# A change to a kernel

A Trainium2 kernel in Tile for eight cores. Each change is traced through the code before it is run; then its result is given, and at the end why.

## The inputs

From the reference program:

~~~python
D_MODEL = 2048
BATCH = 1
SEQ = 512
DEPTH = 1
MEM_LEN = 256
ROPE_THETA = 500000.0
EPS = 1e-6
Q_BLOCK = 128
NEG = -1e30
NSA_HEADS = 16
NSA_KV_HEADS = 4
NSA_HPG = NSA_HEADS // NSA_KV_HEADS
NSA_DK = 96
NSA_DV = 64
NSA_ROT = NSA_DK // 4
CMP_BLOCK = 32
CMP_STRIDE = 16
SEL_BLOCK = 64
SEL_TOPK = 16
WINDOW = 512
MLA_HEADS = 16
MLA_NOPE = 64
MLA_ROPE = 32
MLA_DV = 64
MLA_Q_RANK = 512
MLA_KV_RANK = 256
XA_HEADS = 4
XA_DIM = 128
D_FF = 4 * D_MODEL
SPLITS = (NSA_HEADS * NSA_DK,
          NSA_KV_HEADS * NSA_DK, NSA_KV_HEADS * NSA_DV,
          NSA_KV_HEADS * NSA_DK, NSA_KV_HEADS * NSA_DV,
          NSA_KV_HEADS * NSA_DK, NSA_KV_HEADS * NSA_DV,
          NSA_HEADS * 3,
          MLA_Q_RANK, MLA_KV_RANK, MLA_ROPE,
          D_MODEL, D_MODEL)
D_IN = (NSA_HEADS * NSA_DK + 3 * NSA_KV_HEADS * (NSA_DK + NSA_DV) + NSA_HEADS * 3
        + MLA_Q_RANK + MLA_KV_RANK + MLA_ROPE + 2 * D_MODEL)
kernel_name = 'hybrid_nsa_mla_gated_block'
~~~

The reference program's inputs, by name, type and shape, before any split over the cores:

~~~text
x: bfloat16 [1, 512, 2048]
mem: bfloat16 [1, 256, 2048]
g_mix: bfloat16 [1, 2048]
w_in: bfloat16 [1, 2048, 8400]
cmp_pos_k: bfloat16 [1, 32, 96]
cmp_w1_k: bfloat16 [1, 3072, 96]
cmp_w2_k: bfloat16 [1, 96, 96]
cmp_pos_v: bfloat16 [1, 32, 64]
cmp_w1_v: bfloat16 [1, 2048, 64]
cmp_w2_v: bfloat16 [1, 64, 64]
mla_g_q: bfloat16 [1, 512]
mla_w_uq: bfloat16 [1, 512, 1536]
mla_g_kv: bfloat16 [1, 256]
mla_w_uk: bfloat16 [1, 256, 1024]
mla_w_uv: bfloat16 [1, 256, 1024]
w_o_nsa: bfloat16 [1, 1024, 2048]
w_o_mla: bfloat16 [1, 1024, 2048]
w_out: bfloat16 [1, 2048, 2048]
g_xattn: bfloat16 [1, 2048]
g_mem: bfloat16 [1, 2048]
xa_wq: bfloat16 [1, 2048, 512]
xa_wkv: bfloat16 [1, 2048, 1024]
xa_wo: bfloat16 [1, 512, 2048]
g_mlp: bfloat16 [1, 2048]
w_ff1: bfloat16 [1, 2048, 8192]
w_ff2: bfloat16 [1, 8192, 2048]
g_final: bfloat16 [2048]
~~~

## The kernel

This version passes the check below. Parts that the changes do not touch are left out, as marked.

~~~python
import numpy as np
import ml_dtypes
import concourse.bass as bass
from concourse import mybir
BF = mybir.dt.bfloat16
HF = mybir.dt.float16
F32 = mybir.dt.float32
AF = mybir.ActivationFunctionType
ALU = mybir.AluOpType
AX = mybir.AxisListType
C8 = ("core_a", "core_b", "hbm")
EPS = 1e-6
NEG = -1e30
D = 2048
def input_shard_spec():
    return {
# ... lines 17 to 19 left out
        "xa_wq": (None, C8, None),
        "xa_wo": (None, None, C8),
# ... lines 22 to 25 left out
        "w_ff2": (None, C8, None),
# ... lines 27 to 29 left out
def _tables():
    p = np.arange(128)
    bf = []
    ident = np.eye(128, dtype=np.float32)
# ... lines 34 to 36 left out
    for tt in range(4):
# ... lines 38 to 46 left out
    bf = np.concatenate([ident, mask, cmask.reshape(128, 124), w, sel8, ones], 1)
    def rope(dim):
# ... lines 49 to 51 left out
        cc = np.concatenate([c, c], 1).reshape(4, 128, dim).transpose(1, 0, 2)
        ss = np.concatenate([-s, s], 1).reshape(4, 128, dim).transpose(1, 0, 2)
        return cc.reshape(128, -1), ss.reshape(128, -1)
# ... lines 55 to 60 left out
def kernel(tc, ins, outs):
    nc = tc.nc
    V, S, T, SY = nc.vector, nc.scalar, nc.tensor, nc.sync
    out = outs[0]
    pid = nc.partition_id()
    grp = pid // 2
    bft, ft = _tables()
    bfd = nc.inline_tensor(bft, name="ctab_bf")
    fd = nc.inline_tensor(ft, name="ctab_f")
    from contextlib import ExitStack
# ... lines 71 to 86 stand in the diff
            n = 1
            for d in shape:
                n *= d
            e = 2 if dt == F32 else 1
            v = t[0:p, off // 2:off // 2 + n * e]
            if dt != HF:
                v = v.bitcast(dt)
            if len(shape) > 1:
                names = [f"a{i}" for i in range(len(shape))]
                v = v.rearrange("p (" + " ".join(names) + ") -> p " + " ".join(names), **dict(zip(names, shape)))
            return v
        o_all = [P_.tile([128, 8, 2, 256], HF, name=f"oall{h}") for h in range(2)]
        mx_all = [P_.tile([128, 8, 2, 256], HF, name=f"mxall{h}") for h in range(2)]
        h2_all = [P_.tile([128, 8, 516], BF, name=f"h2all{h}") for h in range(2)]
        rs_rcv = [P_.tile([128, 2, 256], BF, name=f"rsrcv{h}") for h in range(2)]
        of = [t[:].rearrange("p a b c -> p (a b c)") for t in o_all]
        mf = [t[:].rearrange("p a b c -> p (a b c)") for t in mx_all]
        hf = [t[:].rearrange("p a b -> p (a b)") for t in h2_all]
        kv_all = [f[:, 0:3840].bitcast(HF).rearrange("p (t r c) -> p t r c", t=2, r=8) for f in hf]
        cg_all = [f[:, 0:3392].bitcast(F32).rearrange("p (t r c) -> p t r c", t=2, r=8) for f in mf]
        q_rcv = [f[:, 0:2064].bitcast(F32).rearrange("p (r c) -> p r c", r=8) for f in of]
        ox_all = [f[:, 2064:3088].rearrange("p (r c) -> p r c", r=8) for f in of]
        oxs = [f[:, 3604:3732] for f in of]
# ... lines 110 to 120 stand in the diff
        xh = sub(R1, 0, [16, 512])
        wg = sub(R1, 16 * KB, [16, 512], BF)
        memT = sub(R1, 0, [16, 256])
# ... lines 124 to 132 stand in the diff
            for d in shape:
                n *= d
# ... lines 135 to 144 stand in the diff
        u = r2([768], F32)
# ... lines 146 to 152 stand in the diff
        mask = cb[:, 128:256]
        cmask = cb[:, 256:380].rearrange("p (t n) -> p t n", t=4)
        wsel = cb[:, 380:620]
        sel8 = cb[0:8, 620:748]
        ones1 = cb[:, 748:749]
# ... lines 158 to 160 left out
        sbt = cf[:, 320:448].rearrange("p (t c) -> p t c", t=4)
        valid = cf[:, 448:449]
        gsum = cf[:, 449:577]
        identh = P_.tile([128, 128], HF, name="identh")
        sg = P_.tile([128, 4, 512], HF, name="sg")
# ... lines 166 to 181 stand in the diff
        gfin = P_.tile([8, 256], BF, name="gfin")
        r2s = P_.tile([128, 4], F32, name="r2s")
        gT = P_.tile([128, 48], F32, name="gT")
        rp = P_.tile([128, 4], F32, name="rp")
        E1s = ExitStack()
        E1 = E1s.enter_context(tc.sbuf_pool(name="early", bufs=1))
        E2 = E1s.enter_context(tc.sbuf_pool(name="early2", bufs=2))
        x = ins["x"][0]
# ... lines 190 to 195 stand in the diff
        w_uk = E1.tile([128, 2, 128], BF, name="w_uk")
        w_uv = E1.tile([128, 2, 128], BF, name="w_uv")
        w2k = E1.tile([96, 96], BF, name="w2k")
        w2v = E1.tile([64, 64], BF, name="w2v")
        pk = E1.tile([32, 96], BF, name="pk")
        pv = E1.tile([32, 64], BF, name="pv")
        xo = E1.tile([128, 4, 256], BF, name="xo")
        ld = SY.dma_start
        def load_x(tt):
            ld(out=xt[tt], in_=x[tt * 128:(tt + 1) * 128, :])
# ... lines 206 to 208 left out
        ld(out=cb[:], in_=bfd[:])
        ld(out=g42[0:16, :], in_=rows(ins["g_mix"][0]))
        load_x(1)
        ld(out=a1a[:, :, 0:240], in_=wcols(pid * 240 + 1536, 240))
        ld(out=a1a[:, :, 240:346], in_=wcols(pid * 106 + 3456, 106))
        load_x(2)
        load_x(3)
        ld(out=g42[16:32, :], in_=rows(ins["g_mem"][0]))
        ld(out=g42[32:34, :], in_=rows(ins["g_xattn"][0]))
        ld(out=g42[34:36, :], in_=rows(ins["g_mlp"][0]))
        ld(out=a1q, in_=wcols(pid * 192, 192))
        ld(out=cf[:], in_=fd[:])
        ld(out=gB[:, 0:512], in_=ins["mla_g_q"][:, :].to_broadcast([128, 512]))
        ld(out=gB[:, 512:768], in_=ins["mla_g_kv"][:, :].to_broadcast([128, 256]))
        ld(out=w_uq[:], in_=ins["mla_w_uq"][0].rearrange("(k p) c -> p k c", p=128))
        ld(out=w_uk[:], in_=ins["mla_w_uk"][0].rearrange("(k p) c -> p k c", p=128))
        ld(out=w_uv[:], in_=ins["mla_w_uv"][0].rearrange("(k p) c -> p k c", p=128))
        ld(out=pk[:], in_=ins["cmp_pos_k"][0])
        ld(out=pv[:], in_=ins["cmp_pos_v"][0])
        ld(out=w2k[:], in_=ins["cmp_w2_k"][0])
        ld(out=w2v[:], in_=ins["cmp_w2_v"][0])
# ... lines 230 to 241 stand in the diff
            cc.wait_inc(s, 16, acquire=[acq])
        V.tensor_copy(identh[:], ident)
        onesf = E1.tile([128, 128], F32, name="onesf")
        V.memset(onesf[:], 1.0)
        rb = E1.tile([128, 512], F32, name="rb")
        tp = tps(BF)
        T.transpose(tp[:, 0:16], g42[0:16, :], ident[0:16, 0:16])
        V.tensor_copy(gT[:, 0:16], tp[:, 0:16])
# ... lines 250 to 263 left out
        def rms_rows(t, n, junk):
            ss = SM.tile([128, 1], F32, tag="ss", name="ss")
            S.activation(junk, t.bitcast(BF), AF.Square, accum_out=ss[:])
            r = SM.tile([128, 1], F32, tag="rs", name="rs")
            V.tensor_scalar(r[:], ss[:], n * EPS, None, ALU.add)
            rsqrt(r[:], 1)
            return r
# ... lines 271 to 278 stand in the diff
                V.tensor_tensor(dst[:, b * 8:b * 8 + nv, col0:col0 + 128], tv[:, 0:nv, :],
                                gT[:, gcol + b * 8:gcol + b * 8 + nv].unsqueeze(2).to_broadcast([128, nv, 128]), ALU.mult)
                for k in range(nv, 8):
                    S.activation(dst[:, b * 8 + k, col0:col0 + 128], tv[:, k, :], AF.Identity,
                                 scale=gT[:, gcol + b * 8 + k:gcol + b * 8 + k + 1])
        def rope(x3, c3, s3, half, shape):
            ta = E2.tile(shape, F32, tag="ropea", name="ropea")
            tb = E2.tile(shape, F32, tag="ropeb", name="ropeb")
            V.tensor_tensor(ta[:], x3, c3, ALU.mult)
            V.tensor_tensor(tb[:, :, :, 0:half], x3[:, :, :, half:2 * half], s3[:, :, :, 0:half], ALU.mult)
            V.tensor_tensor(tb[:, :, :, half:2 * half], x3[:, :, :, 0:half], s3[:, :, :, half:2 * half], ALU.mult)
# ... lines 290 to 296 stand in the diff
            p2 = SM.tile([128, 1], F32, tag="p2", name="p2")
            V.tensor_scalar(p2[:].bitcast(I32), r[:].bitcast(I32), 23, 23, ALU.arith_shift_right, ALU.arith_shift_left)
            V.tensor_scalar(xt[tt], xt[tt], p2[:], None, ALU.mult)
            ip = SM.tile([128, 1], F32, tag="ip2", name="ip2")
            V.tensor_scalar(ip[:].bitcast(I32), p2[:].bitcast(I32), -1.0, float(0x7F000000), ALU.mult, ALU.add)
            V.tensor_scalar(rp[:, tt:tt + 1], r[:], ip[:], None, ALU.mult)
        def x_stage(h):
# ... lines 304 to 306 left out
            for b in range(4):
                tp = tps(BF)
                tv = tp[:].rearrange("p (k t c) -> p k t c", k=4, t=2)
                for t in range(2):
                    for k in range(4):
                        T.transpose(tv[:, k, t, :], xt[2 * h + t][:, (b * 4 + k) * 128:(b * 4 + k + 1) * 128], ident)
                for k in range(4):
                    kk_ = b * 4 + k
                    gk = gT[:, kk_:kk_ + 1]
                    S.activation(xh[:, kk_, hs], tp[:, k * 256:(k + 1) * 256], AF.Identity, scale=gk)
                    V.scalar_tensor_tensor(xl[:, kk_, hs], tp[:, k * 256:(k + 1) * 256], gk, xh[:, kk_, hs], ALU.mult, ALU.subtract)
# ... lines 318 to 324 stand in the diff
                S.activation(cgs[h][:, t, :], ps[:, 240:346], AF.Identity, scale=rp[:, tt:tt + 1])
                V.tensor_scalar(kvs[h][:, t, :], ps[:, 0:240], rp[:, tt:tt + 1], None, ALU.mult)
            send(cg_all[h], cgs[h], cg_all[h], repeat="R p t c -> S p t R c")
# ... lines 328 to 337 stand in the diff
                V.tensor_scalar(qn[:, t], ps[:, 0:192].rearrange("p (h c) -> p h c", h=2), rp[:, tt:tt + 1], SC, ALU.mult, ALU.mult)
# ... lines 339 to 347 stand in the diff
                    T.transpose(tv[:, hh, t, :], qn16[:, t, hh, :], identh[:])
            S.copy(qT[:, :, h * 256:(h + 1) * 256], tp[0:96, 0:512].rearrange("p (h c) -> p h c", h=2))
        kT = E1.tile([96, 2, 512], HF, name="kT")
        vv = E1.tile([128, 4, 3, 64], HF, name="vv")
        vm = E1.tile([128, 4, 128], HF, name="vm")
        kp = E1.tile([96, 2, 512], HF, name="kp")
        vp = E1.tile([64, 2, 512], HF, name="vp")
        gsg = E1.tile([128, 4, 2, 3], F32, name="gsg")
        posT = E1.tile([96, 64], F32, name="posT")
        kccT = E1.tile([96, 31], HF, name="kccT")
        vcc = [E1.tile([16, 64], HF, name=f"vcc{h}") for h in range(2)]
        def mla_prep(h):
# ... lines 360 to 362 left out
            for t in range(2):
                junk = u.bitcast(BF)
                S.activation(junk[:, 0:512], cv[:, t, 48:560], AF.Square, accum_out=ssq[:, 0, t:t + 1])
                S.activation(junk[:, 512:768], cv[:, t, 560:816], AF.Square, accum_out=ssq[:, 1, t:t + 1])
# ... lines 367 to 369 left out
            S.activation(gsg[:, 2 * h:2 * h + 2, :, :].rearrange("p t h c -> p t (h c)"), cv[:, :, bass.ds(pid * 6, 6)], AF.Tanh, scale=0.5)
# ... lines 371 to 374 left out
            V.tensor_tensor(krn[:, 1, :, 64:96], krf[:, :, 0, :], krn[:, 0, :, 64:96], ALU.subtract)
            for t in range(2):
                tt = 2 * h + t
                V.scalar_tensor_tensor(u[:, 0:512], cv[:, t, 48:560], rq[:, 0, t:t + 1], gB[:, 0:512], ALU.mult, ALU.mult)
                V.scalar_tensor_tensor(u[:, 512:768], cv[:, t, 560:816], rq[:, 1, t:t + 1], gB[:, 512:768], ALU.mult, ALU.mult)
# ... lines 380 to 386 stand in the diff
                    T.transpose(tp[0:96, 768:896], krn[:, e, t, :], identh[:])
                    (V.tensor_copy if e else S.copy)(cT[e][:, :, t * 128:(t + 1) * 128], tv)
                    V.tensor_copy(kmT[e][64:96, :, tt * 128:(tt + 1) * 128], tp[64:96, 768:896].unsqueeze(1).to_broadcast([32, 2, 128]))
            hs = slice(h * 256, (h + 1) * 256)
            ps = acc()
# ... lines 392 to 396 left out
            S.copy(kmT[0][0:64, :, hs], pv2)
            V.tensor_tensor(kmT[1][0:64, :, hs], pv2, kmT[0][0:64, :, hs], ALU.subtract)
            for t in range(2):
                tt = 2 * h + t
                ps = acc()
# ... lines 402 to 405 left out
                ps = acc()
                for k in range(2):
                    T.matmul(ps[:, 0:128], cT[0][:, 4 + k, t * 128:(t + 1) * 128], w_uv[:, k, :], start=(k == 0), stop=(k == 1))
                S.copy(vm[:, tt, :], ps[:, 0:128])
            rope(qmf[:, :, :, 64:96], cbt[:, 2 * h:2 * h + 2, :].unsqueeze(2).to_broadcast([128, 2, 2, 32]),
# ... lines 411 to 417 stand in the diff
                    for hh in range(2):
                        T.transpose(tv[:, e, hh, t, :], qmn[:, e, t, hh, :], identh[:])
            S.copy(qmT[0][:, :, hs], tp[0:96, 0:512].rearrange("p (h c) -> p h c", h=2))
            V.tensor_copy(qmT[1][:, :, hs], tp[0:96, 512:1024].rearrange("p (h c) -> p h c", h=2))
        def nsa_prep(h):
            kvv = kv_all[h].rearrange("p t r c -> p t (r c)")
            kk = E2.tile([128, 2, 3, 96], HF, tag="kk", name="kk")
            for t in range(2):
                src = kvv[:, t, :].rearrange("p (k c) -> p k c", k=3)
                V.tensor_copy(kk[:, t, :, :], src[:, :, bass.ds(grp * 96, 96)])
                V.tensor_copy(vv[:, 2 * h + t, :, :], src[:, :, bass.ds(grp * 64 + 384, 64)])
# ... lines 429 to 435 stand in the diff
                    T.transpose(tv[:, kd, t, :], kk[:, t, kd, :], identh[:])
            for t in range(2):
                T.transpose(tp[0:64, 768 + t * 128:896 + t * 128], vv[:, 2 * h + t, 0, :], identh[:])
            S.copy(kT[:, :, hs], tp[0:96, 256:768].rearrange("p (k c) -> p k c", k=2))
            for i in range(2):
                V.tensor_tensor(kp[:, i, hs].rearrange("p (n j) -> p n j", j=16), tp[0:96, 0:256].rearrange("p (n j) -> p n j", j=16),
                                posT[:, i * 16:(i + 1) * 16].unsqueeze(1).to_broadcast([96, 16, 16]), ALU.add)
                V.tensor_tensor(vp[:, i, hs].rearrange("p (n j) -> p n j", j=16), tp[0:64, 768:1024].rearrange("p (n j) -> p n j", j=16),
                                posT[0:64, 32 + i * 16:32 + (i + 1) * 16].unsqueeze(1).to_broadcast([64, 16, 16]), ALU.add)
# ... lines 445 to 447 left out
        def attn(tt, hh, kind):
            nk = tt + 1
            qs_ = slice(tt * 128, (tt + 1) * 128)
            if kind == 2:
                terms = [(qmT[0][:, hh, qs_], kmT[0][:, hh, :]), (qmT[1][:, hh, qs_], kmT[0][:, hh, :]), (qmT[0][:, hh, qs_], kmT[1][:, hh, :])]
            else:
                terms = [(qT[:, hh, qs_], kT[:, kind, :])]
            s = psS.tile([128, 512], F32, tag="s", name="s")
# ... lines 456 to 458 left out
            T.matmul(s[:, tt * 128:nk * 128], ident, mask, start=False, stop=True)
            nm = SM.tile([128, 1], F32, tag="nm", name="nm")
            V.tensor_reduce(nm[:], s[:, 0:nk * 128], AX.X, ALU.max, negate=True)
            p = E2.tile([128, 512], HF, tag="p", name="p")
            j = kind + 1 if kind < 2 else 3
            S.activation(p[:, 0:nk * 128], s[:, 0:nk * 128], AF.Exp, bias=nm[:], accum_out=sums[tt][:, j, hh:hh + 1])
            tp = tps()
            for k in range(nk):
                T.transpose(tp[:, k * 128:(k + 1) * 128], p[:, k * 128:(k + 1) * 128], identh[:])
            pt = E2.tile([128, 512], HF, tag="pt", name="pt")
            ptc[0] += 1
            (V.tensor_copy if ptc[0] % 2 else S.copy)(pt[:, 0:nk * 128], tp[:, 0:nk * 128])
# ... lines 471 to 474 left out
        def compress(h):
            n0, nb = (0, 15) if h == 0 else (15, 16)
            for (pt, w1, n, outp) in ((kp, w1k, 96, "k"), (vp, w1v, 64, "v")):
                ps = acc()
# ... lines 479 to 484 left out
                g = E2.tile([96, 16], HF, tag="gg", name="gg")
# ... lines 486 to 490 left out
                S.activation(u_, u_, AF.Tanh, scale=0.7978845608028654)
                V.scalar_tensor_tensor(g_, u_, 1.0, xs_, ALU.add, ALU.mult)
                ps2 = acc()
# ... lines 494 to 499 left out
        def cmp_attn(tt, hh):
            nb = 15 if tt < 2 else 31
            s = psS.tile([128, 512], F32, tag="s", name="s")
            T.matmul(s[:, 0:nb], qT[:, hh, tt * 128:(tt + 1) * 128], kccT[:, 0:nb], start=True, stop=False)
            T.matmul(s[:, 0:nb], ident, cmask[:, tt, 0:nb], start=False, stop=True)
            nm = SM.tile([128, 1], F32, tag="nm", name="nm")
            V.tensor_reduce(nm[:], s[:, 0:nb], AX.X, ALU.max, negate=True)
            p = E2.tile([128, 32], HF, tag="pc", name="pc")
            S.activation(p[:, 0:nb], s[:, 0:nb], AF.Exp, bias=nm[:], accum_out=sums[tt][:, 0, hh:hh + 1])
            tp = tps()
            T.transpose(tp[0:15, 0:128], p[:, 0:15], identh[:])
            pt = E2.tile([16, 256], HF, tag="ptc", name="ptc")
# ... lines 512 to 519 left out
        def start_tt(tt):
            sums[tt] = P_.tile([128, 4, 2], F32, name=f"sums{tt}")
            ops_[tt] = psO.tile([128, 4, 2, 64], F32, tag="o", name="o")
        def combine(tt):
            rs = SM.tile([128, 4, 2], F32, tag="rsum", name="rsum")
            V.reciprocal(rs[:], sums[tt][:])
            for hh in range(2):
                g = gsg[:, tt, hh, :]
                gt = SM.tile([128, 3], F32, tag="gt", name="gt")
                V.tensor_scalar(gt[:], g, 0.5, 0.5, ALU.mult, ALU.add)
# ... lines 530 to 536 stand in the diff
            V.tensor_tensor(on[:, 0, :], tmp[:, 0, :], tmp[:, 2, :], ALU.add)
            V.tensor_copy(on[:, 1, :], tmp[:, 3, :])
            tp = tps()
            for i in range(2):
                T.transpose(tp[:, i * 128:(i + 1) * 128], on[:, i, :], identh[:])
            h, t = tt // 2, tt % 2
            S.copy(oT[h][:, :, t * 128:(t + 1) * 128], tp[:, 0:256].rearrange("p (i c) -> p i c", i=2))
        def attention(tt):
            start_tt(tt)
            for kind in (2, 0, 1):
                for hh in range(2):
                    attn(tt, hh, kind)
            for hh in range(2):
                cmp_attn(tt, hh)
# ... lines 551 to 560 stand in the diff
            for m in range(2):
                ld(out=memt[m].bitcast(BF), in_=ins["mem"][0, m * 128:(m + 1) * 128, :])
            wkvd = ins["xa_wkv"][0]
            ld(out=wkv[:, :, 0:128], in_=wkvd[:, bass.ds(grp * 128, 128)].rearrange("(k p) c -> p k c", p=128))
            ld(out=wkv[:, :, 128:256], in_=wkvd[:, bass.ds(grp * 128 + 512, 128)].rearrange("(k p) c -> p k c", p=128))
            mfl = memT.rearrange("p k c -> p (k c)")
# ... lines 567 to 578 stand in the diff
            for i in range(4):
                ld(out=wf1[:, i * 4:(i + 1) * 4, :], in_=ins["w_ff1"][0][i * 512:(i + 1) * 512, :].rearrange("(k p) c -> p k c", p=128))
        def proj(h):
            hs = slice(h * 256, (h + 1) * 256)
            for m in range(2):
                ps = acc()
# ... lines 585 to 591 stand in the diff
                V.tensor_tensor(mxs[h][:, m, :], t1, t2, ALU.add)
            send(mx_all[h][:], mxs[h], mx_all[h][:], repeat="R p i c -> S p R i c")
        HH = W2
        def partial_ss(src, dstps):
            sq = HH.tile([128, 2, 256], BF, tag="sqb", name="sq")
            S.activation(sq[:], src, AF.Square)
# ... lines 598 to 605 left out
        def outq(h):
            hs = slice(h * 256, (h + 1) * 256)
            ps = acc()
            for m in range(2):
# ... lines 610 to 617 stand in the diff
            V.tensor_tensor(hg[:, 1], hgf[:], hg[:, 0], ALU.subtract)
            pss = acc()
            partial_ss(hT[:, :, hs], pss)
            V.tensor_copy(qs[h][:, :, 128].rearrange("p (d q) -> p d q", q=2), pss[:, 0:2].unsqueeze(1).to_broadcast([128, 4, 2]))
            for i in range(2):
                ps = acc()
                for j in range(2):
                    hd = 2 * i + j
                    for m in range(2):
                        for e in range(2):
                            T.matmul(ps[:, j * 256:(j + 1) * 256], w_xq[:, m, hd * 128:(hd + 1) * 128], hg[:, e, m, :], start=(m + e == 0), stop=(m + e == 2))
                (V.tensor_copy if i else S.copy)(qs[h][:, 4 * i:4 * i + 4, 0:128], ps[:].rearrange("p (s c) -> p s c", s=4))
            send(q_rcv[h], qs[h], q_rcv[h], rearrange="R p S c -> S p R c")
        def xattn(h):
            qf = SM.tile([128, 129], F32, tag="qf", name="qf")
            V.tensor_reduce(qf[:], q_rcv[h].rearrange("p r c -> p c r"), AX.X, ALU.add)
            ss = qf[:, 128:129]
            qx = SM.tile([128, 2, 128], BF, tag="qx", name="qx")
# ... lines 636 to 642 stand in the diff
            V.tensor_scalar(rx[:], ss, 1.0 / D, EPS, ALU.mult, ALU.add)
            rsqrt(rx[:], 1)
            nm = SM.tile([128, 1], F32, tag="nm", name="nm")
            V.tensor_reduce(nm[:], s[:, 0:256], AX.X, ALU.max, negate=True)
            V.tensor_tensor(nm[:], nm[:], rx[:], ALU.mult)
            p = W2.tile([128, 256], HF, tag="sqb", name="px")
            sm = SM.tile([128, 1], F32, tag="smx", name="smx")
# ... lines 650 to 661 stand in the diff
            send(ox_all[h], oxs[h], ox_all[h], repeat="R p c -> S p R c")
        def xout(h):
            hs = slice(h * 256, (h + 1) * 256)
            ps = acc()
            for m in range(2):
                for k in range(4):
                    T.matmul(ps[:, m * 256:(m + 1) * 256], w_xo[:, k, m * 128:(m + 1) * 128],
                             ox_all[h][:, 2 * k:2 * k + 2, :].rearrange("p q c -> p (q c)"), start=(k == 0), stop=(k == 3))
            V.tensor_tensor(hT[:, :, hs], ps[:].rearrange("p (m c) -> p m c", m=2), hT[:, :, hs], ALU.add)
            for m in range(2):
                V.tensor_scalar(h2s[h][:, m * 256:(m + 1) * 256], hT[:, m, hs], gT[:, 34 + m:35 + m], None, ALU.mult)
            pss = acc()
            partial_ss(hT[:, :, hs], pss)
            V.tensor_copy(h2s[h][:, 512:516].rearrange("p (t o) -> p t o", t=2), split_hl(pss))
# ... lines 676 to 682 stand in the diff
            S.copy(rss[:], tp[:, 0:512].rearrange("p (t c) -> p t c", t=2))
            send(rs_rcv[h][:], rss[:], rs_rcv[h][:], rearrange="R (S a) t c -> S (R a) t c", sizes={"a": 16})
        with nc.named_scope("x_stage0"):
            x_stage(0)
        with nc.named_scope("a1_stage0"):
            a1_stage(0)
        with nc.named_scope("x_stage1"):
# ... lines 690 to 722 stand in the diff
            attention(0)
        with nc.named_scope("attention1"):
            attention(1)
        send(o_all[0][:], oT[0][:], o_all[0][:], repeat="R p i c -> S p R i c")
        with nc.named_scope("nsa_prep1"):
            nsa_prep(1)
        with nc.named_scope("mla_prep1"):
# ... lines 730 to 742 stand in the diff
            memory()
        with nc.named_scope("outq0"):
            outq(0)
        with nc.named_scope("attention2"):
# ... lines 747 to 766 stand in the diff
            V.tensor_reduce(ssr[:], h2_all[h][:, :, 512:516].rearrange("p r (t o) -> p t r o", t=2), AX.XY, ALU.add)
# ... lines 768 to 774 stand in the diff
                S.activation(rl[:], ps[:, 0:256], AF.Relu)
                V.tensor_tensor(y[:, f, hs], rl[:], rl[:], ALU.mult)
# ... lines 777 to 792 stand in the diff
            xattn(1)
        with nc.named_scope("xout1"):
            xout(1)
        with nc.named_scope("ff10"):
# ... lines 797 to 807 left out
        for tt in range(4):
            h, t = tt // 2, tt % 2
            ps = acc()
            T.matmul(ps[:, 0:256], ident, rs_rcv[h][:, t, :], start=True, stop=False)
            for c in range(8):
                T.matmul(ps[:, 0:256], wsel[:, 112 - 16 * c:240 - 16 * c], ff_rcv[tt][:, c * 256:(c + 1) * 256], start=False, stop=(c == 7))
            junk = L.tile([128, 256], BF, tag="junkf", name="junkf")
            ss = SM.tile([128, 1], F32, tag="ssf", name="ssf")
            S.activation(junk[:], ps[:, 0:256], AF.Square, accum_out=ss[:])
            ps2 = acc()
            T.matmul(ps2[:, 0:1], gsum, ss[:], start=True, stop=True)
# ... lines 819 to 827 left out
~~~

## The check

Each version is built for the chip and then run in the instruction-level simulator with its race detector on. The run must end, and the outputs must be finite and agree with the reference within bounds. A version can fail by a data race, a semaphore race, a deadlock, NaN or inf, wrong values, a read of memory that it has not written, or a refusal by the build. The simulator fills memory that was never written with NaN and refuses most reads of bytes that still belong to an earlier tile. Tile gives a tile its slot at its first write; tiles of one tag take their slots in the order in which the code first writes them, while other ready work may be reordered; a deadlock over slots is found when the kernel is built.

## Change 1, to the kernel above

~~~diff
--- before.py
+++ after.py
@@ -71,16 +71,24 @@
     st = ExitStack()
     with st:
         P_ = st.enter_context(tc.sbuf_pool(name="persist", bufs=1))
+        W1 = st.enter_context(tc.sbuf_pool(name="work1", bufs=1))
         W2 = st.enter_context(tc.sbuf_pool(name="work2", bufs=2))
         SM = st.enter_context(tc.sbuf_pool(name="small", bufs=4))
         psA = st.enter_context(tc.psum_pool(name="psA", bufs=2))
         psS = st.enter_context(tc.psum_pool(name="psS", bufs=2))
         psT = st.enter_context(tc.psum_pool(name="psT", bufs=2))
-        psO = st.enter_context(tc.psum_pool(name="psO", bufs=2))
+        psO = st.enter_context(tc.psum_pool(name="psO", bufs=1))
+        psF = st.enter_context(tc.psum_pool(name="psF", bufs=1))
         I32 = mybir.dt.int32
         SC = 96.0 ** -0.5
         def acc():
             return psA.tile([128, 512], F32, tag="acc", name="acc")
+        def accS():
+            return psS.tile([128, 512], F32, tag="s", name="s")
+        def fil():
+            return psF.tile([128, 512], F32, tag="f", name="f")
+        def as16(t, dt=HF):
+            return t[:].bitcast(dt)
         def tps(dt=HF):
             return psT.tile([128, 1024], dt, tag="tp", name="tp")
         def sub(t, off, shape, dt=HF, p=128):
@@ -110,11 +118,15 @@
         qs = [hf[1][:, h * 2064:(h + 1) * 2064].bitcast(F32).rearrange("p (r c) -> p r c", r=8) for h in range(2)]
         ff_rcv = [of[t // 2][:, (t % 2) * 2048:(t % 2 + 1) * 2048].bitcast(BF) for t in range(4)]
         fin = [mf[t // 2][:, (t % 2) * 2048:(t % 2 + 1) * 2048].bitcast(BF).rearrange("p (r f) -> p r f", r=8) for t in range(4)]
+        KB = 1024
         R0 = P_.tile([128, 8192], HF, name="R0")
         R1 = P_.tile([128, 16384], HF, name="R1")
-        R2 = P_.tile([128, 17408], HF, name="R2")
-        KB = 1024
-        xt = [sub(R0, t * 4 * KB, [2048], BF) for t in range(4)]
+        R2 = P_.tile([128, 8192], HF, name="R2")
+        R3 = P_.tile([128, 8608], HF, name="R3")
+        hT = P_.tile([128, 2, 512], F32, name="hT")
+        hTf = hT[:].rearrange("p a b -> p (a b)").bitcast(BF)
+        xt = [hTf, of[0][:, 0:2048].bitcast(BF), of[1][:, 0:2048].bitcast(BF), of[1][:, 2048:4096].bitcast(BF)]
+        xl = sub(R0, 0, [16, 512])
         w_on = sub(R0, 0, [8, 256], BF)
         w_om = sub(R0, 4 * KB, [8, 256], BF)
         w_out = sub(R0, 8 * KB, [16, 256], BF)
@@ -124,9 +136,13 @@
         wkv = sub(R1, 8 * KB, [16, 256], BF)
         memt = [sub(R1, (16 + 4 * m) * KB, [2048]) for m in range(2)]
         wf1 = sub(R1, 0, [16, 1024], BF)
-        a1a = sub(R2, 0, [16, 346], BF)
-        a1q = sub(R2, 11072, [16, 192], BF)
-        xl = sub(R2, 17216, [16, 512])
+        a1a = sub(R3, 0, [16, 346], BF)
+        a1q = sub(R3, 11072, [16, 192], BF)
+        w1k = sub(R3, 0, [32, 96], BF, 96)
+        w1v = sub(R3, 6 * KB, [32, 64], BF, 64)
+        w_xq = sub(R3, 10 * KB, [2, 512], BF)
+        w_xo = sub(R3, 12 * KB, [4, 256], BF)
+        xT = sub(R3, 14 * KB, [2, 512], BF)
         o = [0]
         def r2(shape, dt=HF, p=128):
             n = (4 if dt == F32 else 2)
@@ -135,10 +151,6 @@
             off = o[0]
             o[0] += (n + 31) // 32 * 32
             return sub(R2, off, shape, dt, p)
-        w1k = r2([32, 96], BF, 96)
-        w1v = r2([32, 64], BF, 64)
-        qmT = [r2([2, 512], HF, 96) for e in range(2)]
-        kmT = [r2([2, 512], HF, 96) for e in range(2)]
         cT = [r2([6, 256]) for e in range(2)]
         krf = r2([2, 1, 32], F32)
         krn = r2([2, 2, 96])
@@ -146,7 +158,7 @@
         cn = r2([2, 768])
         qmf = r2([2, 2, 96], F32)
         qmn = r2([2, 2, 2, 96])
-        wf2 = sub(R2, 0, [8, 2048], BF)
+        wf2a = sub(R2, 0, [4, 2048], BF)
         cb = P_.tile([128, bft.shape[1]], BF, name="cb")
         cf = P_.tile([128, ft.shape[1]], F32, name="cf")
         ident = cb[:, 0:128]
@@ -166,16 +178,14 @@
         sgt = sg[:].rearrange("p a b -> p (a b)")
         kvs = [sub(sgt, h * 960, [2, 240]) for h in range(2)]
         cgs = [sub(sgt, 1920 + h * 848, [2, 106], F32) for h in range(2)]
-        hT = P_.tile([128, 2, 512], F32, name="hT")
-        xjunk = hT[:].rearrange("p a b -> p (a b)").bitcast(BF)
+        qk = P_.tile([128, 4096], HF, name="qk")
+        qmT = [sub(qk, e * 2 * KB, [2, 512], HF, 96) for e in range(2)]
+        kmT = [sub(qk, (4 + e * 2) * KB, [2, 512], HF, 96) for e in range(2)]
         mxs_ = [P_.tile([128, 516], HF, name=f"mxs{h}") for h in range(2)]
         mxs = [t[:, 0:512].rearrange("p (a b) -> p a b", a=2) for t in mxs_]
         h2s = [t[:].bitcast(BF) for t in mxs_]
         oT = [P_.tile([128, 2, 256], HF, name=f"oT{h}") for h in range(2)]
         rss = P_.tile([128, 2, 256], BF, name="rss")
-        w_xq = P_.tile([128, 2, 512], BF, name="w_xq")
-        w_xo = P_.tile([128, 4, 256], BF, name="w_xo")
-        xT = P_.tile([128, 2, 512], BF, name="xT")
         kx = P_.tile([128, 256], HF, name="kx")
         vx = P_.tile([128, 2, 128], HF, name="vx")
         gF = P_.tile([128, 256], F32, name="gF")
@@ -190,6 +200,9 @@
         win = ins["w_in"][0]
         def wcols(off, n):
             return win[:, bass.ds(off, n)].rearrange("(k p) c -> p k c", p=128)
+        all_recv = [t[:] for t in o_all + mx_all + h2_all + rs_rcv]
+        cc = st.enter_context(tc.collective(replica_groups=[list(range(8))], shared_outs=all_recv, sems=30))
+        sems = list(cc.sems)
         g42 = E1.tile([48, 128], BF, name="g42")
         gB = E1.tile([128, 768], BF, name="gB")
         w_uq = E1.tile([128, 4, 192], BF, name="w_uq")
@@ -230,12 +243,7 @@
         ld(out=wg[:, :, 0:256], in_=wcols(pid * 256 + 4304, 256))
         ld(out=wg[:, :, 256:512], in_=wcols(pid * 256 + 6352, 256))
         ld(out=xo[:], in_=x[:, bass.ds(pid * 256, 256)].rearrange("(t p) c -> p t c", p=128))
-        ld(out=w_xq[:], in_=ins["xa_wq"][0].rearrange("(k p) c -> p k c", p=128))
-        ld(out=w_xo[:], in_=ins["xa_wo"][0].rearrange("(k p) c -> p k c", p=128))
         ld(out=gfin[:], in_=ins["g_final"].rearrange("(c f) -> c f", c=8))
-        all_recv = [t[:] for t in o_all + mx_all + h2_all + rs_rcv]
-        cc = st.enter_context(tc.collective(replica_groups=[list(range(8))], shared_outs=all_recv, sems=30))
-        sems = list(cc.sems)
         def send(dst, src, acq, **kw):
             s = sems.pop(0)
             cc.remote_dma_broadcast_einops(dst, src, remote_sem=s, **kw)
@@ -271,8 +279,8 @@
         def norm_T(xtile, r, dst, gcol, col0):
             V.tensor_scalar(xtile, xtile.bitcast(BF), r[:], float(D) ** 0.5, ALU.mult, ALU.mult)
             for b in range(2):
-                tp = tps()
-                tv = tp[:].rearrange("p (k c) -> p k c", k=8)
+                tp = as16(fil())
+                tv = tp.rearrange("p (k c) -> p k c", k=8)
                 for k in range(8):
                     T.transpose(tv[:, k, :], xtile[:, (b * 8 + k) * 128:(b * 8 + k + 1) * 128], identh[:])
                 nv = 8 if b == 0 else 4
@@ -290,7 +298,7 @@
             V.tensor_tensor(x3, ta[:], tb[:], ALU.add)
         def x_rows(tt):
             ss = SM.tile([128, 1], F32, tag="ss", name="ss")
-            S.activation(xjunk, xt[tt], AF.Square, accum_out=ss[:])
+            S.activation(of[0][:, 2048:4096].bitcast(BF), xt[tt], AF.Square, accum_out=ss[:])
             r = SM.tile([128, 1], F32, tag="rs", name="rs")
             V.tensor_scalar(r[:], ss[:], 1.0 / D, EPS, ALU.mult, ALU.add)
             rsqrt(r[:], 1)
@@ -318,7 +326,7 @@
         def a1_stage(h):
             for t in range(2):
                 tt = 2 * h + t
-                ps = acc()
+                ps = accS()
                 for e, xx in enumerate((xh, xl)):
                     for k in range(16):
                         T.matmul(ps[:, 0:346], xx[:, k, tt * 128:(tt + 1) * 128], a1a[:, k, :], start=(k + e == 0), stop=(k + e == 16))
@@ -328,10 +336,10 @@
             send(kv_all[h], kvs[h], kv_all[h], repeat="R p t c -> S p t R c")
         qT = E1.tile([96, 2, 512], HF, name="qT")
         def q_stage(h):
-            qn = W2.tile([128, 2, 2, 96], F32, tag="hg", name="qn")
+            qn = W1.tile([128, 2, 2, 96], F32, tag="hg", name="qn")
             for t in range(2):
                 tt = 2 * h + t
-                ps = acc()
+                ps = fil()
                 for e, xx in enumerate((xh, xl)):
                     for k in range(16):
                         T.matmul(ps[:, 0:192], xx[:, k, tt * 128:(tt + 1) * 128], a1q[:, k, :], start=(k + e == 0), stop=(k + e == 16))
@@ -339,9 +347,9 @@
             rope(qn[:, :, :, 0:24],
                  ca[:, 2 * h:2 * h + 2, :].unsqueeze(2).to_broadcast([128, 2, 2, 24]),
                  sa[:, 2 * h:2 * h + 2, :].unsqueeze(2).to_broadcast([128, 2, 2, 24]), 12, [128, 2, 2, 24])
-            tp = tps()
+            tp = as16(fil())
             tv = tp[0:96, 0:512].rearrange("p (h t c) -> p h t c", h=2, t=2)
-            qn16 = W2.tile([128, 2, 2, 96], HF, tag="sqb", name="qn16")
+            qn16 = W1.tile([128, 2, 2, 96], HF, tag="qn16", name="qn16")
             S.copy(qn16[:], qn[:])
             for t in range(2):
                 for hh in range(2):
@@ -380,7 +388,7 @@
                 S.copy(cn[:, 0, :], u[:])
                 V.tensor_tensor(cn[:, 1, :], u[:], cn[:, 0, :], ALU.subtract)
                 for e in range(2):
-                    tp = tps()
+                    tp = as16(acc())
                     tv = tp[:, 0:768].rearrange("p (k c) -> p k c", k=6)
                     for k in range(6):
                         T.transpose(tv[:, k, :], cn[:, e, k * 128:(k + 1) * 128], identh[:])
@@ -411,7 +419,7 @@
                  sbt[:, 2 * h:2 * h + 2, :].unsqueeze(2).to_broadcast([128, 2, 2, 32]), 16, [128, 2, 2, 32])
             S.copy(qmn[:, 0], qmf[:])
             V.tensor_tensor(qmn[:, 1], qmf[:], qmn[:, 0], ALU.subtract)
-            tp = tps()
+            tp = as16(acc())
             tv = tp[0:96, :].rearrange("p (e h t c) -> p e h t c", e=2, h=2, t=2)
             for e in range(2):
                 for t in range(2):
@@ -429,7 +437,7 @@
             rope(kk[:, :, :, 0:24], ca[:, 2 * h:2 * h + 2, :].unsqueeze(2).to_broadcast([128, 2, 3, 24]),
                  sa[:, 2 * h:2 * h + 2, :].unsqueeze(2).to_broadcast([128, 2, 3, 24]), 12, [128, 2, 3, 24])
             hs = slice(h * 256, (h + 1) * 256)
-            tp = tps()
+            tp = as16(acc())
             tv = tp[0:96, 0:768].rearrange("p (k t c) -> p k t c", k=3, t=2)
             for kd in (1, 2, 0):
                 for t in range(2):
@@ -530,7 +538,7 @@
                 V.tensor_tensor(rs[:, 0:3, hh], rs[:, 0:3, hh], gt[:], ALU.mult)
             if tt == 0:
                 V.tensor_scalar(rs[:, 0, :], rs[:, 0, :], valid, None, ALU.mult)
-            tmp = W2.tile([128, 4, 128], F32, tag="t1", name="otmp")
+            tmp = W1.tile([128, 4, 128], F32, tag="otmp", name="otmp")
             V.tensor_tensor(tmp[:].rearrange("p k (h c) -> p k h c", h=2), ops_[tt][:], rs[:].unsqueeze(3).to_broadcast([128, 4, 2, 64]), ALU.mult)
             on = E2.tile([128, 2, 128], HF, tag="on", name="on")
             V.tensor_tensor(tmp[:, 0, :], tmp[:, 0, :], tmp[:, 1, :], ALU.add)
@@ -551,10 +559,10 @@
             combine(tt)
         def gates():
             for m in range(4):
-                ps = acc()
+                ps = fil()
                 for k in range(16):
                     T.matmul(ps[:], wg[:, k, m * 128:(m + 1) * 128], xh[:, k, :], start=(k == 0), stop=(k == 15))
-                gz = W2.tile([128, 512], F32, tag="t1", name="gz")
+                gz = W1.tile([128, 512], F32, tag="gz", name="gz")
                 V.tensor_tensor(gz[:], ps[:], rb[:], ALU.mult)
                 S.activation(sg[:, m, :], gz[:], AF.Tanh, scale=0.5)
         def memory():
@@ -567,12 +575,12 @@
             rm = [rms_rows(memt[m], D, mfl[:, m * 2048:(m + 1) * 2048]) for m in range(2)]
             for m in range(2):
                 norm_T(memt[m], rm[m], memT, 16, m * 128)
-            ps = acc()
+            ps = fil()
             for k in range(16):
                 T.matmul(ps[:, 0:256], wkv[:, k, 0:128], memT[:, k, :], start=(k == 0), stop=(k == 15))
             V.tensor_copy(kx[:], ps[:, 0:256])
             for m in range(2):
-                ps = acc()
+                ps = fil()
                 for k in range(16):
                     T.matmul(ps[:, 0:128], memT[:, k, m * 128:(m + 1) * 128], wkv[:, k, 128:256], start=(k == 0), stop=(k == 15))
                 V.tensor_copy(vx[:, m, :], ps[:, 0:128])
@@ -585,7 +593,7 @@
                 for ab, w in ((0, w_on), (1, w_om)):
                     for r in range(8):
                         T.matmul(ps[:, ab * 256:(ab + 1) * 256], w[:, r, m * 128:(m + 1) * 128], o_all[h][:, r, ab, :], start=(r == 0), stop=(r == 7))
-                tt_ = W2.tile([128, 512], F32, tag="t1", name="t1")
+                tt_ = W1.tile([128, 512], F32, tag="t1", name="t1")
                 t1, t2 = tt_[:, 0:256], tt_[:, 256:512]
                 V.scalar_tensor_tensor(t1, sg[:, m, hs], 1.0, ps[:, 0:256], ALU.add, ALU.mult)
                 V.scalar_tensor_tensor(t2, sg[:, 2 + m, hs], 1.0, ps[:, 256:512], ALU.add, ALU.mult)
@@ -610,8 +618,8 @@
                 for k in range(16):
                     T.matmul(ps[:, m * 256:(m + 1) * 256], w_out[:, k, m * 128:(m + 1) * 128], mx_all[h][:, k // 2, k % 2, :], start=(k == 0), stop=(k == 15))
             V.scalar_tensor_tensor(hT[:, :, hs], ps[:].rearrange("p (m c) -> p m c", m=2), 0.5, xT[:, :, hs], ALU.mult, ALU.add)
-            hgf = W2.tile([128, 2, 256], F32, tag="t1", name="hgf")
-            hg = W2.tile([128, 2, 2, 256], BF, tag="hg", name="hg")
+            hgf = W1.tile([128, 2, 256], F32, tag="t1", name="hgf")
+            hg = W1.tile([128, 2, 2, 256], BF, tag="hg", name="hg")
             for m in range(2):
                 V.tensor_scalar(hgf[:, m, :], hT[:, m, hs], gT[:, 32 + m:33 + m], None, ALU.mult)
             S.copy(hg[:, 0], hgf[:])
@@ -636,7 +644,7 @@
             V.tensor_scalar(qf[:, 0:128], qf[:, 0:128], 128.0 ** -0.5, None, ALU.mult)
             V.tensor_copy(qx[:, 0, :], qf[:, 0:128])
             V.tensor_tensor(qx[:, 1, :], qf[:, 0:128], qx[:, 0, :], ALU.subtract)
-            s = psS.tile([128, 512], F32, tag="s", name="s")
+            s = fil()
             for e in range(2):
                 T.matmul(s[:, 0:256], qx[:, e, :], kx[:], start=(e == 0), stop=(e == 1))
             rx = SM.tile([128, 1], F32, tag="rx", name="rx")
@@ -650,12 +658,12 @@
             S.activation(p[:], s[:, 0:256], AF.Exp, bias=nm[:], scale=rx[:], accum_out=sm[:])
             V.reciprocal(sm[:], sm[:])
             V.tensor_scalar(p[:], p[:], sm[:], None, ALU.mult)
-            tp = tps()
+            tp = as16(fil())
             for m in range(2):
                 T.transpose(tp[:, m * 128:(m + 1) * 128], p[:, m * 128:(m + 1) * 128], identh[:])
             pt = W2.tile([128, 256], HF, tag="sqb", name="ptx")
             V.tensor_copy(pt[:], tp[:, 0:256])
-            ps = acc()
+            ps = fil()
             for m in range(2):
                 T.matmul(ps[:, 0:128], vx[:, m, :], pt[:, m * 128:(m + 1) * 128], start=(m == 0), stop=(m == 1))
             S.copy(oxs[h], ps[:, 0:128])
@@ -676,7 +684,7 @@
             send(h2_all[h][:], h2s[h], h2_all[h][:], repeat="R p c -> S p R c")
             hb = W2.tile([128, 2, 256], BF, tag="sqb", name="hb")
             S.copy(hb[:], hT[:, :, hs])
-            tp = tps(BF)
+            tp = as16(acc(), BF)
             for t in range(2):
                 for m in range(2):
                     T.transpose(tp[:, t * 256 + m * 128:t * 256 + (m + 1) * 128], hb[:, m, t * 128:(t + 1) * 128], ident)
@@ -690,33 +698,28 @@
             x_stage(1)
         with nc.named_scope("a1_stage1"):
             a1_stage(1)
-        for tt in range(4):
-            dg = W2.tile([128, 128], F32, tag="t1", name="diag")
-            V.tensor_scalar(dg[:], ident, rp[:, tt:tt + 1], None, ALU.mult)
-            ps = acc()
-            T.matmul(ps[:, 0:128], onesf[:], dg[:], start=True, stop=True)
-            S.copy(rb[:, tt * 128:(tt + 1) * 128], ps[:, 0:128])
+        with nc.named_scope("nsa_prep0"):
+            nsa_prep(0)
+        with nc.named_scope("mla_prep0"):
+            mla_prep(0)
         with nc.named_scope("q_stage0"):
             q_stage(0)
         with nc.named_scope("q_stage1"):
             q_stage(1)
-        tp = tps(BF)
+        tp = as16(fil(), BF)
         T.transpose(tp[0:96, 0:32], pk[:], ident[0:32, 0:32])
         T.transpose(tp[0:64, 32:64], pv[:], ident[0:32, 0:32])
+        T.transpose(tp[:, 64:100], g42[0:36, :], ident[0:36, 0:36])
         V.tensor_copy(posT[:, 0:32], tp[0:96, 0:32])
         V.tensor_copy(posT[0:64, 32:64], tp[0:64, 32:64])
-        tp = tps(BF)
-        T.transpose(tp[:, 0:36], g42[0:36, :], ident[0:36, 0:36])
-        V.tensor_copy(gT[:, 16:36], tp[:, 16:36])
+        V.tensor_copy(gT[:, 16:36], tp[:, 80:100])
         ld(out=w1k, in_=ins["cmp_w1_k"][0].rearrange("(j d) c -> d j c", d=96))
         ld(out=w1v, in_=ins["cmp_w1_v"][0].rearrange("(j d) c -> d j c", d=64))
         ld(out=w_on, in_=ins["w_o_nsa"][0].rearrange("(k p) c -> p k c", p=128))
         ld(out=w_om, in_=ins["w_o_mla"][0].rearrange("(k p) c -> p k c", p=128))
         ld(out=w_out, in_=ins["w_out"][0].rearrange("(k p) c -> p k c", p=128))
-        with nc.named_scope("nsa_prep0"):
-            nsa_prep(0)
-        with nc.named_scope("mla_prep0"):
-            mla_prep(0)
+        ld(out=w_xq, in_=ins["xa_wq"][0].rearrange("(k p) c -> p k c", p=128))
+        ld(out=w_xo, in_=ins["xa_wo"][0].rearrange("(k p) c -> p k c", p=128))
         with nc.named_scope("compress0"):
             compress(0)
         with nc.named_scope("attention0"):
@@ -730,13 +733,19 @@
             mla_prep(1)
         with nc.named_scope("compress1"):
             compress(1)
-        with nc.named_scope("gates"):
-            gates()
-        tp = tps(BF)
+        tp = as16(fil(), BF)
         for m in range(2):
             for t in range(4):
                 T.transpose(tp[:, m * 512 + t * 128:m * 512 + (t + 1) * 128], xo[:, t, m * 128:(m + 1) * 128], ident)
-        V.tensor_copy(xT[:], tp[:].rearrange("p (m c) -> p m c", m=2))
+        V.tensor_copy(xT, tp.rearrange("p (m c) -> p m c", m=2))
+        for tt in range(4):
+            dg = W1.tile([128, 128], F32, tag="gz", name="diag")
+            V.tensor_scalar(dg[:], ident, rp[:, tt:tt + 1], None, ALU.mult)
+            ps = fil()
+            T.matmul(ps[:, 0:128], onesf[:], dg[:], start=True, stop=True)
+            S.copy(rb[:, tt * 128:(tt + 1) * 128], ps[:, 0:128])
+        with nc.named_scope("gates"):
+            gates()
         with nc.named_scope("proj0"):
             proj(0)
         with nc.named_scope("memory"):
@@ -747,20 +756,26 @@
             attention(2)
         with nc.named_scope("xattn0"):
             xattn(0)
+        with nc.named_scope("xout0"):
+            xout(0)
         with nc.named_scope("attention3"):
             attention(3)
         send(o_all[1][:], oT[1][:], o_all[1][:], repeat="R p i c -> S p R i c")
-        for i in range(4):
-            ld(out=wf2[:, i * 2:(i + 1) * 2, :], in_=ins["w_ff2"][0][i * 256:(i + 1) * 256, :].rearrange("(k p) c -> p k c", p=128))
+        with nc.named_scope("proj1"):
+            proj(1)
         E1s.close()
         L = st.enter_context(tc.sbuf_pool(name="late", bufs=1))
         L2 = st.enter_context(tc.sbuf_pool(name="late2", bufs=2))
-        ps = acc()
+        wf2b = L.tile([128, 4, 2048], BF, name="wf2b")
+        w2d = ins["w_ff2"][0]
+        for i in range(2):
+            ld(out=wf2a[:, i * 2:(i + 1) * 2, :], in_=w2d[i * 256:(i + 1) * 256, :].rearrange("(k p) c -> p k c", p=128))
+        for i in range(2):
+            ld(out=wf2b[:, i * 2:(i + 1) * 2, :], in_=w2d[512 + i * 256:768 + i * 256, :].rearrange("(k p) c -> p k c", p=128))
+        ps = fil()
         T.matmul(ps[:, 0:256], sel8, gfin[:], start=True, stop=True)
         V.tensor_copy(gF[:], ps[:, 0:256])
-        with nc.named_scope("xout0"):
-            xout(0)
-        y = L.tile([128, 8, 512], BF, name="y")
+        y = sub(qk, 0, [8, 512], BF)
         def ff1(h):
             hs = slice(h * 256, (h + 1) * 256)
             ssr = SM.tile([128, 2], F32, tag="ssr", name="ssr")
@@ -768,7 +783,7 @@
             V.tensor_scalar(ssr[:], ssr[:], 1.0 / D, EPS, ALU.mult, ALU.add)
             V.reciprocal(r2s[:, 2 * h:2 * h + 2], ssr[:])
             for f in range(8):
-                ps = acc()
+                ps = accS()
                 for k in range(16):
                     T.matmul(ps[:, 0:256], wf1[:, k, f * 128:(f + 1) * 128], h2_all[h][:, k // 2, (k % 2) * 256:(k % 2 + 1) * 256], start=(k == 0), stop=(k == 15))
                 rl = L2.tile([128, 256], BF, tag="rl", name="rl")
@@ -777,16 +792,14 @@
         def ff2(tt):
             fs = L2.tile([128, D], BF, tag="fs", name="fs")
             for c in range(4):
-                ps = psS.tile([128, 512], F32, tag="s", name="s") if c % 2 else acc()
+                ps = tps()[:].bitcast(F32)
                 for f in range(8):
-                    T.matmul(ps[:], y[:, f, tt * 128:(tt + 1) * 128], wf2[:, f, c * 512:(c + 1) * 512], start=(f == 0), stop=(f == 7))
+                    T.matmul(ps, y[:, f, tt * 128:(tt + 1) * 128], (wf2a if f < 4 else wf2b)[:, f % 4, c * 512:(c + 1) * 512], start=(f == 0), stop=(f == 7))
                 if c % 2:
-                    V.tensor_scalar(fs[:, c * 512:(c + 1) * 512], ps[:], r2s[:, tt:tt + 1], None, ALU.mult)
+                    V.tensor_scalar(fs[:, c * 512:(c + 1) * 512], ps, r2s[:, tt:tt + 1], None, ALU.mult)
                 else:
-                    S.activation(fs[:, c * 512:(c + 1) * 512], ps[:], AF.Identity, scale=r2s[:, tt:tt + 1])
+                    S.activation(fs[:, c * 512:(c + 1) * 512], ps, AF.Identity, scale=r2s[:, tt:tt + 1])
             send(ff_rcv[tt], fs[:], ff_rcv[tt], rearrange="R (S a) c -> S (R a) c", sizes={"a": 16})
-        with nc.named_scope("proj1"):
-            proj(1)
         with nc.named_scope("outq1"):
             outq(1)
         with nc.named_scope("xattn1"):
~~~

### Trace

1. Diff walk.
- Pools: W1 added (bufs=1). psO goes from 2 to 1, and psF (1 bank) is added. `accS`, `fil` and `as16` are new names.
- Layout: `KB` moves up and R2 shrinks to 8192 elements. R3 is new and holds a1a, a1q, then w1k, w1v, w_xq, w_xo and xT. `xl` moves to R0. `xt` moves into hT, of[0] and of[1]. qmT/kmT move to `qk`, and wf2 becomes wf2a plus wf2b.
- The collective is created before the loads, and the w_xq/w_xo loads move later.
- norm_T, q_stage, gates, memory and xattn take `fil()`. a1_stage and ff1 take `accS()`. The transposes of mla_prep, nsa_prep and xout use `acc()`. ff2 uses `tps()` as F32.
- W2 tags t1/hg move to W1, with new tags qn16, otmp and gz.
- Order: nsa_prep(0)/mla_prep(0) go before q_stage(0). The diag/rb block moves to just before gates. xout(0) goes before attention(3), and proj(1) before `E1s.close()`. `y` is a view of qk.

2. PSUM. psA 2 + psS 2 + psT 2 + psO 1 + psF 1 = 8 banks, each tile 2048 B. `as16(fil())` turns [128,512] F32 into [128,1024] of a 2-byte type, and `tps()[:].bitcast(F32)` goes back to 512. Both fit one bank exactly.

3. R3 and R2 bytes. a1a is 16*346*2 = 11072; a1q is 6144, ending at 17216 = 8608*2. w1k takes 0..6144, w1v 6144..10240, w_xq up to 12288, w_xo up to 14336 and xT up to 16384, so all are inside. The r2 list is cT 2*3072, krf 256, krn 768, u 3072, cn 3072, qmf 1536, qmn 1536: 16384, exactly R2. qk: qmT 0..4096, kmT 4096..8192, and y is 8*512*2 = 8192. All fit.

4. SBUF total, visible bytes, early phase. Persist: o_all, mx_all, h2_all and rs_rcv 51328; R0–R3 82752 (134080); hT 4096, cb 1504, cf 2336, identh 256, sg 4096, qk 8192 (154560); mxs 2112, oT 2048, rss 1024, kx/vx/gF/gfin 2560, small ones about 400: about 162700. W1 is 2048*4 + 768 = 8960 and W2 2048. SM is about 6100, E1 about 21000 and E2 about 2*5472. The sum is near 211800, against about 208 KiB = 212992. Some tags are in left-out lines, so the exact total cannot be formed; the visible part fits.

5. Can one psF bank deadlock? xattn: `s = fil()` is last read by the Exp into p. `tp = as16(fil())` is first written by transposes of p, after that. `ps = fil()` follows the copy of tp into pt. Each later tile needs only data copied out of the earlier one. q_stage's trips t=0 and t=1 end in the qn write before tp. No tile of the tag is held across another.

6. psO with one slot: attention(0) ends in `combine(tt)`, which reads ops_[0] into tmp before attention(1) first writes its tile. This costs overlap only. W1's single slots (t1 by tt_ then hgf; gz by diag then gz) are used and consumed in sequence as well.

7. Do the new xt places collide with remote writes? xt[2] and xt[3] lie in of[1]. o_all[1] is sent after attention(3), which needs every core's kv half 1, and that depends on the transposes of xt[2] and xt[3]. xt[1] is read before kv half 0 is made. The Square's junk in of[0][2048:4096] for tt = 2, 3 is the weaker case: a peer's o_all[0] send needs half 0 as data. Whether the earlier `cc.wait_inc` for half 1 or a ready signal orders that send is not settled by the printed lines. It remains a possible race, on some schedules only.

8. The moved prep. nsa_prep(0) now stands right after a1_stage(1), before `q_stage(0)`. What does it read? kv_all[0], ca/sa, identh, and in its last lines:
`V.tensor_tensor(kp[:, i, hs]..., posT[:, i * 16:(i + 1) * 16].unsqueeze(1)..., ALU.add)` and `posT[0:64, 32 + i * 16:...]` for vp.
Who writes posT? `posT = E1.tile([96, 64], F32, ...)` only declares it. The printed writers are `V.tensor_copy(posT[:, 0:32], tp[0:96, 0:32])` and `V.tensor_copy(posT[0:64, 32:64], ...)`. In the new order these stand after q_stage(1), hence after nsa_prep(0). Before the change nsa_prep(0) came after them.

9. Could scheduling rescue it? Dependencies follow the traced order: the read in nsa_prep(0) comes first, so the later copies become write-after-read and must wait for it. No dependency makes the add wait for the copies. For h=0, i=0, kp[:,0,0:256] adds posT[:,0:16], which nothing has written; i=1 and the vp adds likewise. posT also has no first write behind which it would have received its slot. The pk and pv loads are early, but they fill other tiles. No printed earlier line writes posT, and the copies kept in place are its initialisation. nsa_prep(1) comes later and would be fine. The failure is certain on every schedule.

10. Does mla_prep(0) have the same trouble? It reads gB, w_uq, w_uk, w_uv (loaded early), cg_all[0], cf tables and identh, and writes R2 scratch and qk. Its visible inputs are all written earlier.

11. Remaining places. gT: rows 16..35 of g42 land in columns 80..99 of tp, matching `tp[:, 80:100]`; its consumers memory, outq and xout come later. w1k/w1v load after the reads of a1a/a1q, and compress(0) follows. w_on loads over xl after q_stage(1). rb is written before gates. wf2a is loaded after mla_prep(1); f < 4 picks wf2a and f % 4 indexes both halves. y is written after attention(3)'s last kmT reads.

12. Weighing: the read of posT ahead of any write is certain and early, ahead of the possible junk race in of[0] and the tight space sum. The forecast is a refused read of never-written memory; were it let through, the fill would give NaN in kp and vp.

Verdict before the run: it reads memory that it has not written, or goes out of bounds (chance of passing: 4 in 100).

### Result

The version read memory that it had not written, or went out of bounds.

~~~text
concourse.bass_interp.WorkerFailure: Worker process crashed during simulation: 1 (exit code 1), 2 (exit code 1), 3 (exit code 1), 4 (exit code 1), 5 (exit code 1), 7 (exit code 1), 8 (exit code 1)
Worker 1 raised RuntimeError: Attempt to read data for sbuf tensor posT_217 (id: 55) accessed memory that's uninitialized
(The other workers' errors are in this exception's `raised`, and on stderr.)
~~~

## Trying a fix

Steps 8 and 9 found this fault. The uninitialized `posT_217` is `posT`, which `nsa_prep(0)` adds before either copy has filled it. A repair must put both copies ahead of those adds. Moving their block keeps the early prep; its `gT` copy can move along.

~~~diff
--- before.py
+++ after.py
@@ -699,4 +699,11 @@
         with nc.named_scope("a1_stage1"):
             a1_stage(1)
+        tp = as16(fil(), BF)
+        T.transpose(tp[0:96, 0:32], pk[:], ident[0:32, 0:32])
+        T.transpose(tp[0:64, 32:64], pv[:], ident[0:32, 0:32])
+        T.transpose(tp[:, 64:100], g42[0:36, :], ident[0:36, 0:36])
+        V.tensor_copy(posT[:, 0:32], tp[0:96, 0:32])
+        V.tensor_copy(posT[0:64, 32:64], tp[0:64, 32:64])
+        V.tensor_copy(gT[:, 16:36], tp[:, 80:100])
         with nc.named_scope("nsa_prep0"):
             nsa_prep(0)
@@ -707,11 +714,4 @@
         with nc.named_scope("q_stage1"):
             q_stage(1)
-        tp = as16(fil(), BF)
-        T.transpose(tp[0:96, 0:32], pk[:], ident[0:32, 0:32])
-        T.transpose(tp[0:64, 32:64], pv[:], ident[0:32, 0:32])
-        T.transpose(tp[:, 64:100], g42[0:36, :], ident[0:36, 0:36])
-        V.tensor_copy(posT[:, 0:32], tp[0:96, 0:32])
-        V.tensor_copy(posT[0:64, 32:64], tp[0:64, 32:64])
-        V.tensor_copy(gT[:, 16:36], tp[:, 80:100])
         ld(out=w1k, in_=ins["cmp_w1_k"][0].rearrange("(j d) c -> d j c", d=96))
         ld(out=w1v, in_=ins["cmp_w1_v"][0].rearrange("(j d) c -> d j c", d=64))
~~~

The adds now follow both writes of `posT`, and `pk`, `pv` and `g42` are loaded earlier. The block takes the single `psF` slot before `q_stage(0)`, and its three copies release it without needing a later tile. No tile is added, so the space total stays. The failing version built and reached simulation, so space and slots fitted. What remains is a hidden fault in later reordered stages, or the possible race on the junk in `of[0]`. Chance of passing: 84 in 100.

The patched version passed the check.

The run confirms that filling `posT` before `nsa_prep(0)` removes the fault; the patched version was not run on a chip. The patch cures it, because real writes now precede the adds. It keeps all of the change except the late place of this block. The fault did not need the third transpose and the `gT` copy to move, and no run tested them alone.

## Why change 1 failed

The deciding rule is that Tile takes dependencies in traced order: in straight code like this kernel's, with no loop, critical section or manual dependency, a read waits for writes of its bytes traced before it and not for one traced later. It comes from the way Tile tracks tile accesses, and the message agrees with it. Before the change, the copies stood ahead of `nsa_prep(0)`.

A chip would be harmed too (not run): the adds would take leftover SBUF bytes into `kp` and `vp` for the first half, and so into the compressed keys and values.

The trace in hindsight. The forecast was right, and by the true cause. Step 8 decided it by asking who writes the tile, and step 9 closed it with the order of the accesses; both hold. The recounts agree: R2 sums to 16384, R3 ends at 17216, and the persistent pool comes to about 162700.

Steps 4 and 7 rested partly on left-out or undecided lines and were marked so. The patched version keeps the `of[0]` junk write, the layouts, the single `psF` bank and the pool sizes. Its pass shows that space suffices, that the build found no slot deadlock, and that the detector reported no race on the junk write; on the chip that last doubt stays open.

To carry over. When a stage is moved earlier under Tile, list every tile it reads and find each one's writer above the new position, because a tile that is only declared there is read before it holds anything and the later write is ordered after the read.
